# A change to a kernel

A Trainium2 kernel in Tile. Each change is traced through the code before it is run; then its result is given, and at the end why.

## The inputs

From the reference program:

~~~python
D_MODEL = 2048
BATCH = 1
SEQ = 256
DEPTH = 1
GDN_HEADS = 8
GDN_DK = 128
GDN_DV = 128
GDN_CONV = 4
GDN_CHUNK = 64
FOX_HEADS = 8
FOX_DH = 128
FOX_BLOCK = 128
MEM_LEN = 256
MEM_HEADS = 4
MEM_DH = 256
D_FF = 4 * D_MODEL
N_BRANCH = 3
EPS = 1e-6
GDN_QK = GDN_HEADS * GDN_DK
GDN_V = GDN_HEADS * GDN_DV
GDN_QKV = 2 * GDN_QK + GDN_V
FOX_W = FOX_HEADS * FOX_DH
MEM_W = MEM_HEADS * MEM_DH
IN_SPLITS = (GDN_QKV, GDN_V, GDN_HEADS, GDN_HEADS, FOX_W, FOX_W, FOX_W, FOX_HEADS, MEM_W, N_BRANCH * D_MODEL)
D_IN = 2 * GDN_QK + 2 * GDN_V + 2 * GDN_HEADS + 3 * FOX_W + FOX_HEADS + MEM_W + N_BRANCH * D_MODEL
kernel_name = "hybrid_gdn_fox_memory_block"
_drawn_inputs = setup_inputs
def setup_inputs(seed: int = 0) -> dict:
    key = jax.random.key(seed)
    ks = jax.random.split(key, 24)
    L, D = DEPTH, D_MODEL
    nrm = lambda k, shape, fan_in: jax.random.normal(k, shape, jnp.float32) * (fan_in ** -0.5)
    gain = lambda k, shape: 1.0 + 0.02 * jax.random.normal(k, shape, jnp.float32)
    a_log = jnp.log(jax.random.uniform(ks[5], (L, GDN_HEADS), jnp.float32, 1.0, 16.0))
    dt = jnp.exp(jax.random.uniform(ks[6], (L, GDN_HEADS), jnp.float32, np.log(1e-3), np.log(1e-1)))
    dt_bias = dt + jnp.log(-jnp.expm1(-dt))
    return {
        "x": jax.random.normal(ks[0], (BATCH, SEQ, D), jnp.float32),
        "mem": jax.random.normal(ks[1], (BATCH, MEM_LEN, D), jnp.float32),
        "g_mix": gain(ks[2], (L, D)),
        "w_in": nrm(ks[3], (L, D, D_IN), D),
        "conv_w": nrm(ks[4], (L, GDN_CONV, GDN_QKV), GDN_CONV),
        "a_log": a_log,
        "dt_bias": dt_bias,
        "gdn_norm_g": gain(ks[7], (L, GDN_DV)),
        "fox_b_f": jax.random.uniform(ks[8], (L, FOX_HEADS), jnp.float32, 1.0, 4.0),
        "fox_q_norm": gain(ks[9], (L, FOX_DH)),
        "fox_k_norm": gain(ks[10], (L, FOX_DH)),
        "g_mem": gain(ks[11], (L, D)),
        "w_mem_kv": nrm(ks[12], (L, D, 2 * MEM_W), D),
        "mem_q_norm": gain(ks[13], (L, MEM_DH)),
        "mem_k_norm": gain(ks[14], (L, MEM_DH)),
        "w_up_gdn": nrm(ks[15], (L, GDN_V, D), GDN_V),
        "w_up_fox": nrm(ks[16], (L, FOX_W, D), FOX_W),
        "w_up_mem": nrm(ks[17], (L, MEM_W, D), MEM_W),
        "w_out": nrm(ks[18], (L, D, D), D),
        "g_mlp": gain(ks[19], (L, D)),
        "w_ff1": nrm(ks[20], (L, D, D_FF), D),
        "w_ff2": nrm(ks[21], (L, D_FF, D), D_FF),
    }
def setup_inputs(seed=0):
    import zlib
    import numpy as np
    out = dict(_drawn_inputs(seed))
    spreads = {}
    factors = {'g_mix': 4.197,
     'gdn_norm_g': 8.0,
     'fox_q_norm': 8.0,
     'fox_k_norm': 8.0,
     'g_mem': 8.0,
     'mem_q_norm': 8.0,
     'mem_k_norm': 8.0,
     'g_mlp': 3.354}
    for name, (base, spread) in spreads.items():
        noise = np.random.default_rng([zlib.crc32(name.encode()), seed]).standard_normal(out[name].shape)
        drawn = base * np.exp(spread * noise) if base else spread * noise
        out[name] = __import__('jax').numpy.asarray(drawn.astype(out[name].dtype))
    for name, factor in factors.items():
        out[name] = (out[name] * factor).astype(out[name].dtype)
    return out
~~~

## The kernel

This version passes the check below.

~~~python
from contextlib import ExitStack
import numpy as np
import concourse.bass as bass
import concourse.tile as tile
from concourse import mybir
from concourse._compat import with_exitstack
F32 = mybir.dt.float32
F32R = mybir.dt.float32r
AF = mybir.ActivationFunctionType
ALU = mybir.AluOpType
AX = mybir.AxisListType
P = 128
D = 2048
S = 256
KT = D // P
H = 8
DFF = 4 * D
EPS = 1e-6
NEG = -1e30
C_GX, C_GM, C_GL, C_CONV = 0, 16, 32, 48
C_GDN, C_FQ, C_FK, C_MQ, C_MK, C_BIAS, C_ALOG = 144, 145, 146, 147, 149, 151, 152
NPK = 153
K_ID, K_ONE, K_GMASK, K_FMASK, K_M32, K_TBD, K_PBD, K_EV, K_OD, K_RST = (
    0, 128, 256, 640, 1024, 1152, 1156, 1160, 1161, 1162)
NCST = K_RST + 256
N4, N2, NT = 22, 7, 4
NWF, NHI, NLO = 4, 5, 5
XB = 3
PRI = 100
@with_exitstack
def body(ctx: ExitStack, tc: tile.TileContext, I, out, dbg=None):
    nc = tc.nc
    cp = ctx.enter_context(tc.tile_pool(name="cp", bufs=1))
    wp = ctx.enter_context(tc.tile_pool(name="wp", bufs=3))
    s4 = ctx.enter_context(tc.tile_pool(name="s4", bufs=N4))
    s2p = ctx.enter_context(tc.tile_pool(name="s2p", bufs=N2))
    tp = ctx.enter_context(tc.tile_pool(name="tp", bufs=2))
    sp = ctx.enter_context(tc.tile_pool(name="sp", bufs=1))
    pacc = ctx.enter_context(tc.tile_pool(name="pacc", bufs=4, space=bass.MemoryType.PSUM))
    psm = ctx.enter_context(tc.tile_pool(name="psm", bufs=4, space=bass.MemoryType.PSUM))
    dr = ctx.enter_context(tc.tile_pool(name="dr", bufs=1, space=bass.MemoryType.DRAM))
    cnt = [0]
    def nm(s):
        cnt[0] += 1
        return f"{s}{cnt[0]}"
    def t4(name, shape=(P, 4, 256), dt=F32):
        return s4.tile(list(shape), dt, tag="s4", name=nm(name))
    def t2(name, shape=(P, 2, 256), dt=F32):
        return s2p.tile(list(shape), dt, tag="s2", name=nm(name))
    class Blocks:
        def __init__(self, name, n=8, dt=F32):
            self.t = [t4(name, dt=dt) for _ in range(n // 4)]
        def __getitem__(self, k):
            if isinstance(k, slice):
                return self.t[k.start // 4][:, k.start % 4:k.start % 4 + k.stop - k.start, :]
            return self.t[k // 4][:, k % 4, :]
    class Split:
        def __init__(self, name, n=8):
            self.h, self.l = Blocks(name + "h", n, F32R), Blocks(name + "l", n, F32R)
        def __call__(self, k):
            return self.h[k], self.l[k]
    class Pairs:
        def __init__(self, name, n):
            self.t = [t4(name, (P, 2, 2, 256), F32R) for _ in range(n // 2)]
        def __call__(self, k):
            t = self.t[k // 2]
            return t[:, k % 2, 0, :], t[:, k % 2, 1, :]
        def both(self, k):
            return self.t[k // 2][:, k % 2].rearrange("p a t -> p (a t)")
    def sm():
        return psm.tile([P, 512], F32, tag="sm", name=nm("sm"))
    def acc():
        return pacc.tile([P, 512], F32, tag="acc", name=nm("acc"))
    def tap(name, ap):
        if dbg is not None and name in dbg:
            nc.sync.dma_start(dbg[name], ap)
    mm = nc.tensor.matmul
    V, A, G = nc.vector, nc.scalar, nc.gpsimd
    pk = cp.tile([P, NPK], F32, name="pk")
    cst = cp.tile([P, NCST], F32, name="cst")
    nc.sync.dma_start(pk, I["pk"])
    ident = cst[:, K_ID:K_ID + 128]
    ones = cst[:, K_ONE:K_ONE + 128]
    pwt = cp.tile([P, 4], F32, name="pwt")
    for i, e in enumerate((-0.5, 0.5, -1.0)):
        G.memset(pwt[:, i:i + 1], e)
    def power(o, a, e):
        i = {-0.5: 0, 0.5: 1, -1.0: 2}[e]
        q = o.shape[0]
        n = o.shape[1]
        G.tensor_tensor(o, a, pwt[:q, i:i + 1].to_broadcast([q, n]), ALU.pow)
    bg = []
    def spawn(gen):
        bg.append(gen)
        return gen
    def spawn_now(gen):
        next(spawn(gen))
    def tick():
        for g in list(bg):
            if next(g, 0) == 0:
                bg.remove(g)
    def finish(gen):
        while gen in bg:
            if next(gen, 0) == 0:
                bg.remove(gen)
    def wtile(n=2048):
        return wp.tile([P, n], F32, tag="wf", name=nm("wf"), bufs=NWF)
    def split_half(w, i):
        n = w.shape[1] // 2
        c = w[:, i * n:i * n + n]
        hi = wp.tile([P, n], F32R, tag="whi", name=nm("whi"), bufs=NHI)
        lo = wp.tile([P, n], F32R, tag="wlo", name=nm("wlo"), bufs=NLO)
        A.copy(hi, c)
        V.tensor_tensor(lo, c, hi.bitcast(F32), ALU.subtract)
        return hi, lo
    def weights(src, ahead=PRI):
        with tc.high_priority(ahead):
            w = wtile(src.shape[1])
            nc.sync.dma_start(w, src)
            return [split_half(w, i) for i in range(2)]
    def gemm_a(srcs, act, evac, first=None, final=False):
        ps = [acc(), acc()]
        nk = len(srcs) * 4
        for c, src in enumerate(srcs):
            parts = weights(src) if first is None else first[c]
            order = [(k4, tb) for k4 in range(4) for tb in range(2)]
            if final and c == len(srcs) - 1:
                order.sort(key=lambda o: o[1])
            for k4, tb in order:
                k = c * 4 + k4
                xh, xl = act(k)
                wh, wl = (t[:, k4 % 2 * 512:k4 % 2 * 512 + 512] for t in parts[k4 // 2])
                t = slice(tb * 128, tb * 128 + 128)
                mm(ps[tb], xh[:, t], wh, start=(k == 0), stop=False)
                mm(ps[tb], xh[:, t], wl, start=False, stop=False)
                mm(ps[tb], xl[:, t], wh, start=False, stop=(k == nk - 1))
                if final and k == nk - 1:
                    evac(tb, ps[tb])
            tick()
        for tb in range(2):
            if not final:
                with tc.high_priority(PRI + 50):
                    evac(tb, ps[tb])
    def mm3(o, wh, wl, xh, xl, first, last):
        mm(o, wh, xh, start=first, stop=False)
        mm(o, wl, xh, start=False, stop=False)
        mm(o, wh, xl, start=False, stop=last)
    def gemm_b(srcs, act, dst):
        t = t2("lo")
        for f, src in enumerate(srcs):
            ps = acc()
            parts = weights(src)
            for k in range(KT):
                wh, wl = (t_[:, k % 8 * 128:k % 8 * 128 + 128] for t_ in parts[k // 8])
                ops = [(ps, wh, act.both(k)), (ps[:, 0:256], wl, act(k)[0])]
                if k == KT - 1:
                    ops.reverse()
                for i, (o, w, x) in enumerate(ops):
                    mm(o, w, x, start=(k == 0 and i == 0), stop=(k == KT - 1 and i == 1))
            tick()
            A.copy(t[:, f, :], ps[:, 256:512])
            V.tensor_tensor(dst[:, f, :], ps[:, 0:256], t[:, f, :], ALU.add)
    def gemm_b2(srcs, act, dst):
        t = t2("lo")
        ps = [acc(), acc()]
        with tc.high_priority(PRI):
            w = [wtile(src.shape[1]) for src in srcs]
            for w_, src in zip(w, srcs):
                nc.sync.dma_start(w_, src)
            halves = [[split_half(w_, i) for w_ in w] for i in range(2)]
        for k in range(KT):
            ops = []
            for f in range(2):
                wh, wl = (t_[:, k % 8 * 128:k % 8 * 128 + 128] for t_ in halves[k // 8][f])
                ops.append((f, ps[f], wh, act.both(k)))
                ops.append((f, ps[f][:, 0:256], wl, act(k)[0]))
            ops = ops[0::2] + ops[1::2] if k < KT - 1 else ops[1::2] + ops[0::2]
            for i, (f, o, w_, x) in enumerate(ops):
                mm(o, w_, x, start=(k == 0 and i < 2), stop=(k == KT - 1 and i >= 2))
            if k % 8 == 7:
                tick()
        for f in range(2):
            A.copy(t[:, f, :], ps[f][:, 256:512])
            V.tensor_tensor(dst[:, f, :], ps[f][:, 0:256], t[:, f, :], ALU.add)
    def turned(src, n=4):
        a = s2p.tile([P, 4, n, 32], F32, tag="turn", name=nm("ta"), bufs=NT)
        V.transpose(a, src.rearrange("p (c i b) -> p b c i", b=4, i=32))
        d = dr.tile([P, 4, n * 32], F32, tag=f"turn{n}", bufs=4, name=nm("turn"))
        nc.sync.dma_start(d, a.rearrange("p b c r -> p b (c r)"))
        b = s2p.tile([P, 4, n * 32], F32, tag="turn", name=nm("tb"), bufs=NT)
        nc.sync.dma_start(b, d.rearrange("(a q) b x -> (q b) a x", a=4))
        return b.rearrange("p a (c r) -> p c a r", c=n)
    def in_32(ap):
        return ap.rearrange("p c (a r) -> p c a r", a=4)
    def load_T(src, q):
        xt = t4("xt")
        nc.sync.dma_start(xt, src[:, q * 4:q * 4 + 4, :])
        return xt
    def split_scaled(dst, xt, q, gcol, rows=None, ks=range(4)):
        for k in ks:
            g = pk[:, gcol + q * 4 + k:gcol + q * 4 + k + 1]
            h, l = dst(q * 4 + k)
            if rows is None:
                A.activation(h, xt[:, k, :], AF.Copy, scale=g)
                V.scalar_tensor_tensor(l, xt[:, k, :], g, h.bitcast(F32), ALU.mult, ALU.subtract)
            else:
                V.scalar_tensor_tensor(xt[:, k, :], xt[:, k, :], g, rows, ALU.mult, ALU.mult)
                A.copy(h, xt[:, k, :])
                V.tensor_tensor(l, xt[:, k, :], h.bitcast(F32), ALU.subtract)
    def row_stats(name, src):
        ss = sp.tile([P, 2, 2], F32, name=nm(name))
        for tb in range(2):
            for i in range(2):
                xt = t4("xs", (P, 1024))
                nc.sync.dma_start(xt, src[tb][:, i * 1024:i * 1024 + 1024])
                A.activation(xt, xt, AF.Square, accum_out=ss[:, tb, i:i + 1])
            yield 1
        st = sp.tile([P, 2], F32, name=nm(name))
        V.tensor_reduce(st, ss, AX.X, ALU.add)
        V.tensor_scalar(st, st, 1.0 / D, EPS, ALU.mult, ALU.add)
        power(rstd[name], st, -0.5)
        yield 1
    rstd = {n: sp.tile([P, 2], F32, name="rstd_" + n) for n in ("m", "x")}
    rstd_m, rstd_x = rstd["m"], rstd["x"]
    rbc = cp.tile([P, 256], F32, name="rbc")
    mact, hact = Split("m", 16), Pairs("h", 16)
    xt0, w0 = t4("xt"), wtile()
    first = [[]]
    for i in range(2):
        nc.sync.dma_start(xt0[:, 2 * i:2 * i + 2, :], I["memT"][:, 2 * i:2 * i + 2, :])
        nc.sync.dma_start(w0[:, i * 1024:i * 1024 + 1024], I["w_kv"][0, 0][:, i * 1024:i * 1024 + 1024])
    for i in range(2):
        split_scaled(mact, xt0, 0, C_GM, ks=(2 * i, 2 * i + 1))
        first[0].append(split_half(w0, i))
    for q in range(1, 4):
        split_scaled(mact, load_T(I["memT"], q), q, C_GM)
        first.append(weights(I["w_kv"][0, q], 0))
    def prep_x():
        nc.sync.dma_start(cst, I["cst"])
        yield 1
        for _ in row_stats("m", I["mem"]):
            yield 1
        for _ in row_stats("x", I["x"]):
            yield 1
        pr = sm()
        for tb in range(2):
            dg = tp.tile([P, 128], F32, tag="dg", name=nm("dg"), bufs=1)
            V.tensor_scalar(dg, ident, rstd_x[:, tb:tb + 1], None, ALU.mult)
            mm(pr[:, tb * 128:tb * 128 + 128], ones, dg, start=True, stop=True)
        A.copy(rbc, pr[:, :256])
        yield 1
        for q in range(4):
            xt = load_T(I["xT"], q)
            for i in range(2):
                split_scaled(hact, xt, q, C_GX, rbc, ks=(2 * i, 2 * i + 1))
                yield 1
    gq = cp.tile([P, 3], F32, name="gq")
    V.tensor_scalar(gq[:, 0:1], pk[:, C_FQ:C_FQ + 1], 128 ** -0.5, None, ALU.mult)
    V.tensor_scalar(gq[:, 1:3], pk[:, C_MQ:C_MQ + 2], 256 ** -0.5, None, ALU.mult)
    def head_scale(ps, rs, nh, dh, f2):
        sc = {} if rs is None else {"scale": rs}
        f = tp.tile([P, 4], F32, tag="hnf", name=nm("hnf"), bufs=4)
        sq = t2("sq", (P, 512))
        if nh == 2:
            for h in range(2):
                A.activation(sq[:, h * dh:h * dh + dh], ps[:, h * dh:h * dh + dh], AF.Square, **sc,
                             accum_out=f[:, h:h + 1])
        else:
            A.activation(sq, ps, AF.Square, **sc)
            V.tensor_reduce(f[:, :nh], sq.rearrange("p (h d) -> p h d", h=nh), AX.X, ALU.add)
        V.tensor_scalar(f[:, :nh], f[:, :nh], 1.0 / dh, EPS, ALU.mult, ALU.add)
        power(f2, f[:, :nh], -0.5)
        if rs is not None:
            V.tensor_scalar(f2, f2, rs, None, ALU.mult)
    def heads_T(n, dst, tb, gains):
        pt = turned(n)
        yield 1
        yield 1
        ng = len(gains)
        for gi, g in enumerate(gains):
            A.activation(in_32(dst[:, gi:4:ng, tb * 128:tb * 128 + 128]), pt[:, gi:4:ng], AF.Copy, scale=g)
    def key_T(ps, rs, nh, dh, dst, tb, gains):
        f2 = tp.tile([P, 4], F32, tag="hnf2", name=nm("hnf2"), bufs=4)[:, :nh]
        head_scale(ps, rs, nh, dh, f2)
        n = t2("hn", (P, 512))
        V.tensor_tensor(n.rearrange("p (h d) -> p h d", h=nh), ps.rearrange("p (h d) -> p h d", h=nh),
                        f2.unsqueeze(2).to_broadcast([P, nh, dh]), ALU.mult)
        yield 1
        yield from heads_T(n, dst, tb, gains)
    def query_T(ps, rs, nh, dh, dst, tb, gains, f2):
        head_scale(ps, rs, nh, dh, f2)
        yield from heads_T(ps, dst, tb, gains)
    def split(o_h, o_l, ps):
        A.copy(o_h, ps)
        V.tensor_tensor(o_l, ps, o_h.bitcast(F32), ALU.subtract)
    kTm = [t4("kTm") for _ in range(2)]
    vm = [t4("vm", (P, 2, 512)) for _ in range(2)]
    bg_prep = spawn(prep_x())
    for g in range(2):
        def ev(tb, ps, g=g):
            spawn_now(key_T(ps, rstd_m[:, tb:tb + 1], 2, 256, kTm[g], tb,
                            [pk[:, C_MK + i:C_MK + i + 1] for i in range(2)]))
        gemm_a([I["w_kv"][g, c] for c in range(4)], mact, ev, first if g == 0 else None)
    for g in range(2):
        def ev(tb, ps, g=g):
            A.activation(vm[g][:, tb, :], ps, AF.Copy, scale=rstd_m[:, tb:tb + 1])
        gemm_a([I["w_kv"][2 + g, c] for c in range(4)], mact, ev)
    finish(bg_prep)
    qTm = [t4("qTm") for _ in range(2)]
    fqm = sp.tile([P, 2, 4], F32, name="fqm")
    oM = Split("oM")
    def mem_attn(h):
        pl = sm()
        for tb in range(2):
            for d in range(2):
                c = h % 2 * 2 + d
                mm(pl[:, tb * 256:tb * 256 + 256], qTm[h // 2][:, c, tb * 128:tb * 128 + 128],
                   kTm[h // 2][:, c, :], start=(d == 0), stop=(d == 1))
        L = t2("Lm", (P, 2, 2, 128))
        small = lambda n: tp.tile([P, 2], F32, tag=n, name=nm(n))
        mx, sv, rs = small("mmx"), small("msv"), small("mrs")
        V.tensor_reduce(mx, pl.rearrange("p (b k) -> p b k", b=2), AX.X, ALU.max, negate=True)
        V.tensor_tensor(mx, mx, fqm[:, :, h], ALU.mult)
        for tb in range(2):
            c = slice(tb * 256, tb * 256 + 256)
            A.activation(L[:, :, tb, :], pl[:, c].rearrange("p (b k) -> p b k", b=2), AF.Exp,
                         bias=mx[:, tb:tb + 1], scale=fqm[:, tb, h:h + 1], accum_out=sv[:, tb:tb + 1])
        V.reciprocal(rs, sv)
        for tb in range(2):
            V.tensor_scalar(L[:, :, tb, :], L[:, :, tb, :], rs[:, tb:tb + 1], None, ALU.mult)
        yield 1
        pt = turned(L.rearrange("p b c k -> p (b c k)"))
        yield 1
        yield 1
        pT = t2("pTm", (P, 512))
        A.copy(in_32(pT.rearrange("p (c t) -> p c t", c=4)), pt)
        yield 1
        po = sm()
        for d in range(2):
            for kb in range(2):
                w = h % 2 * 256 + d * 128
                mm(po[:, d * 256:d * 256 + 256], vm[h // 2][:, kb, w:w + 128],
                   pT[:, kb * 256:kb * 256 + 256], start=(kb == 0), stop=(kb == 1))
        split(oM.h[2 * h:2 * h + 2], oM.l[2 * h:2 * h + 2], po.rearrange("p (a t) -> p a t", a=2))
    def mem_heads():
        for h in range(4):
            for _ in mem_attn(h):
                yield 1
            yield 1
    NR = 96
    E = []
    colb = sp.tile([P, 2, 8], F32, name="colb")
    colc = sp.tile([P, 2, 8], F32, name="colc")
    colt = sp.tile([P, 8, 6], F32, name="colt")
    d_row = dr.tile([16, 256], F32, name="d_row")
    def head_scalars():
        pssm = sm()
        wsm = weights(I["w_small"])
        for k in range(KT):
            wh, wl = (t[:, k % 8 * NR:k % 8 * NR + NR] for t in wsm[k // 8])
            mm3(pssm[:NR, :256], wh, wl, *hact(k), k == 0, k == KT - 1)
        rows = [t4("rows", (NR, 4, 256)) for _ in range(2)]
        t_, e_, u_, w_ = (rows[0][:, i, :] for i in range(4))
        r_, mn, bc = (rows[1][:, i, :] for i in range(3))
        beta, cum = bc[0:32], bc
        V.memset(bc[32:64], 0.0)
        V.tensor_scalar(t_, pssm[:NR, :256], pk[:NR, C_BIAS:C_BIAS + 1], None, ALU.add)
        A.activation(e_, t_, AF.Abs)
        A.activation(e_, e_, AF.Exp, scale=-1.0)
        V.tensor_scalar(u_, e_, 1.0, None, ALU.add)
        V.reciprocal(r_, u_)
        V.scalar_tensor_tensor(w_, u_, -1.0, e_, ALU.add, ALU.subtract)
        V.tensor_tensor(w_, w_, r_, ALU.mult)
        A.activation(e_, u_, AF.Ln)
        V.tensor_tensor(w_, e_, w_, ALU.subtract)
        V.tensor_scalar(mn, t_, 0.0, None, ALU.min)
        A.activation(beta, mn[0:32, :], AF.Exp)
        V.tensor_tensor(beta, beta, r_[0:32, :], ALU.mult)
        V.tensor_tensor(mn[64:96, :], mn[64:96, :], w_[64:96, :], ALU.subtract)
        V.tensor_tensor_scan(cum[64:96, :], ones[64:96, 0:1].to_broadcast([32, 256]), mn[64:96, :], 0.0,
                             ALU.mult, ALU.add)
        ea = sp.tile([64, 1], F32, name="ea")
        A.activation(ea[32:64, :], pk[32:64, C_ALOG:C_ALOG + 1], AF.Exp)
        V.tensor_scalar(t_[32:64, :], t_[32:64, :], 0.0, None, ALU.max)
        V.tensor_tensor(w_[32:64, :], w_[32:64, :], t_[32:64, :], ALU.add)
        V.tensor_scalar(w_[32:64, :], w_[32:64, :], ea[32:64, :], -1.0, ALU.mult, ALU.mult)
        gam = t2("gam", (64, 4, 64))
        gam_f = gam.rearrange("p c t -> p (c t)")
        V.tensor_tensor_scan(gam_f[32:64, :], cst[32:64, K_RST:K_RST + 256], w_[32:64, :], 0.0, ALU.mult, ALU.add)
        yield 1
        g_ = gam[32:64]
        gt = sp.tile([64, 4, 1], F32, name="gt")
        V.tensor_copy(gt[32:64], gam[32:64, :, 63:64])
        ct = t4("ct", (64, 4, 4, 64))
        V.memset(ct[32:64], 0.0)
        for c in range(4):
            V.tensor_scalar(ct[32:64, c, c, :], g_[:, c, :], -1.0, None, ALU.mult)
            if c < 3:
                V.tensor_scalar(ct[32:64, c + 1, c, :], g_[:, c, :], -1.0, gt[32:64, c, :], ALU.mult, ALU.add)
        for d in (2, 3):
            for c in range(4 - d):
                V.tensor_scalar(ct[32:64, c + d, c, :], ct[32:64, c + d - 1, c, :], gt[32:64, c + d - 1, :], None,
                                ALU.add)
        ct_f = ct.rearrange("p a c t -> p a (c t)")
        nc.sync.dma_start(d_row[0:8, :], gam_f[32:40, :])
        nc.sync.dma_start(d_row[8:16, :], cum[64:72, :])
        yield 1
        pcol, pct = sm(), sm()
        for tb in range(2):
            nc.tensor.transpose(pcol[:, tb * NR:tb * NR + NR], bc[:, tb * 128:tb * 128 + 128], ident[0:NR, 0:NR])
        for i, (tb, c) in enumerate(((0, 0), (0, 1), (0, 2), (0, 3), (1, 2), (1, 3))):
            nc.tensor.transpose(pct[:, i * 8:i * 8 + 8], ct_f[32:40, c, tb * 128:tb * 128 + 128],
                                ident[32:40, 32:40])
        pc2 = pcol[:, 0:2 * NR].rearrange("p (b r) -> p b r", b=2)
        V.tensor_copy(colb, pc2[:, :, 0:8])
        V.tensor_copy(colc, pc2[:, :, 64:72])
        V.tensor_copy(colt.rearrange("p h s -> p s h"), pct[:, 0:48].rearrange("p (s h) -> p s h", s=6))
    def decay(hf):
        mk = cst[:, K_GMASK:K_GMASK + 384]
        gb = t4("gb")
        nc.sync.dma_start(gb, d_row[hf * 4:hf * 4 + 4, :].partition_broadcast(P))
        e = (t4("Ea", (P, 4, 4, 64)), t2("Eb", (P, 4, 2, 64)))
        yield 1
        for b, (s0, s1) in enumerate(((0, 4), (4, 6))):
            n = (s1 - s0) * 64
            V.tensor_tensor(e[b].rearrange("p h s t -> p h (s t)"), gb[:, :, 256 - n:256],
                            mk[:, s0 * 64:s1 * 64].unsqueeze(1).to_broadcast([P, 4, n]), ALU.add)
            V.tensor_tensor(e[b], e[b], colt[:, hf * 4:hf * 4 + 4, s0:s1].unsqueeze(3).to_broadcast(
                [P, 4, s1 - s0, 64]), ALU.add)
            yield 1
        for b in range(2):
            A.activation(e[b], e[b], AF.Exp)
        E.append([t.rearrange("p h s t -> p h (s t)") for t in e])
    oA = []
    o_tok = [None, None]
    zt = []
    def conv_pair(xp, ft0, dst, then):
        y = t2("cy")
        for f in range(2):
            cw = lambda i: pk[:, C_CONV + (ft0 + f) * 4 + i:C_CONV + (ft0 + f) * 4 + i + 1]
            A.activation(y[:, f, :], xp[:, f, 1:257], AF.Copy, scale=cw(0))
            for i in range(1, 4):
                V.scalar_tensor_tensor(y[:, f, :], xp[:, f, 1 + i:257 + i], cw(i), y[:, f, :], ALU.mult, ALU.add)
        yield 1
        A.activation(dst, y, AF.Silu)
        for _ in then():
            yield 1
    def gdn_gemm(hf):
        kT, qT = t4("kT"), t4("qT")
        vt = t4("vt", (P, 2, 4, 128))
        sums = tp.tile([P, 2, 2, 4], F32, tag="sums", name=nm("sums"))
        nk = tp.tile([P, 2, 4], F32, tag="nk", name=nm("nk"))
        sc = tp.tile([P, 2, 4], F32, tag="sc", name=nm("sc"))
        rq = tp.tile([P, 2, 4], F32, tag="rq", name=nm("rq"))
        flat = lambda t: t.rearrange("p b h -> p (b h)")
        st = dict(kT=kT, qT=qT, vt=vt, rq=rq, sc=sc)
        def squares(w, pr_):
            def then():
                d = (kT, qT)[w][:, pr_ * 2:pr_ * 2 + 2, :]
                sq = t2("ksq")
                A.activation(sq, d, AF.Square)
                yield 1
                pss = sm()
                for f in range(2):
                    for tb in range(2):
                        mm(pss[:, tb * 2 + f:tb * 2 + f + 1], sq[:, f, tb * 128:tb * 128 + 128], ones[:, 0:1],
                           start=True, stop=True)
                V.tensor_scalar(sums[:, w, :, pr_ * 2:pr_ * 2 + 2],
                                pss[:, 0:4].rearrange("p (b f) -> p b f", b=2), EPS, None, ALU.add)
                if pr_ == 1 and w == 0:
                    power(flat(nk), flat(sums[:, 0]), 0.5)
                    power(flat(sc), flat(sums[:, 0]), -1.0)
                    V.tensor_tensor(sc, sc, colb[:, :, hf * 4:hf * 4 + 4], ALU.mult)
                if pr_ == 1 and w == 1:
                    power(flat(rq), flat(sums[:, 1]), -0.5)
                    V.tensor_scalar(rq, rq, 128 ** -0.5, None, ALU.mult)
            return then
        def values(vT, pr_):
            def then():
                pv = turned(vT.rearrange("p f t -> p (f t)"))
                yield 1
                yield 1
                for f in range(2):
                    for tb in range(2):
                        h = pr_ * 2 + f
                        V.tensor_scalar(vt[:, tb, h, :].rearrange("p (a r) -> p a r", a=4), pv[:, f * 2 + tb],
                                        nk[:, tb, h:h + 1], None, ALU.mult)
            return then
        last = None
        for w, base in ((0, 8), (1, 0), (2, 16)):
            for pr_ in range(2):
                ft0 = base + hf * 4 + pr_ * 2
                xp = tp.tile([P, 2, 260], F32, tag="xp", name=nm("xp"), bufs=2)
                V.memset(xp[:, :, 0:4], 0.0)
                gemm_b([I["w_qkv"][ft0], I["w_qkv"][ft0 + 1]], hact, xp[:, :, 4:260])
                if w < 2:
                    dst, then = (kT, qT)[w][:, pr_ * 2:pr_ * 2 + 2, :], squares(w, pr_)
                else:
                    vT = t2("vT")
                    dst, then = vT, values(vT, pr_)
                last = spawn(conv_pair(xp, ft0, dst, then))
        return st, last
    NB, NU = 8, 32
    def gdn_chain(hf, st):
        kT, qT, vt, rq, sc = (st[n] for n in ("kT", "qT", "vt", "rq", "sc"))
        Eh = E[hf]
        Mt = (t4("Mta"), t2("Mtb", (P, 4, 128)))
        At = (t4("Ata"), t2("Atb", (P, 4, 128)))
        def products(dst, rhs, heads):
            for h in heads:
                p = sm()
                mm(p[:, 0:256], kT[:, h, 0:128], rhs[:, h, :], start=True, stop=True)
                mm(p[:, 256:384], kT[:, h, 128:256], rhs[:, h, 128:256], start=True, stop=True)
                for tb, (a0, a1) in enumerate(((0, 256), (256, 384))):
                    V.scalar_tensor_tensor(dst[tb][:, h, :], p[:, a0:a1], sc[:, tb, h:h + 1], Eh[tb][:, h, :],
                                           ALU.mult, ALU.mult)
        for hs in ((0, 1), (2, 3)):
            products(Mt, kT, hs)
            yield 1
        dM = dr.tile([2, 4, P, 32], F32, tag="dM", bufs=2, name=nm("dM"))
        for b in range(4):
            q = slice(b * 32, b * 32 + 32)
            for tb in range(2):
                nc.sync.dma_start(dM[tb, :, q, :].rearrange("h j i -> j h i"), Mt[tb][q, :, q])
        Mu = t4("Mu", (NU, 32, 32))
        nc.sync.dma_start(Mu, dM.rearrange("t h (b j) i -> (t h b) j i", b=4))
        X = t4("X", (NU, 32, 32))
        G.memset(X, 0.0)
        G.memset(X.rearrange("p a b -> p (a b)")[:, 0:1024:33], 1.0)
        for hs in ((0, 1), (2, 3)):
            products(At, qT, hs)
            yield 1
        for j in range(31):
            n = 31 - j
            t = tp.tile([NU, 256], F32, tag="Xt", name=nm("Xt"), bufs=1)[:, 0:n * (j + 1)].rearrange(
                "p (i c) -> p i c", i=n)
            V.tensor_tensor(t, Mu[:, j, j + 1:32].unsqueeze(2).to_broadcast([NU, n, j + 1]),
                            X[:, j:j + 1, 0:j + 1].to_broadcast([NU, n, j + 1]), ALU.mult)
            V.tensor_tensor(X[:, j + 1:32, 0:j + 1], X[:, j + 1:32, 0:j + 1], t, ALU.subtract)
            if j % XB == XB - 1:
                yield 1
        dX = dr.tile([NU, 1024], F32, tag="dX", bufs=2, name=nm("dX"))
        nc.sync.dma_start(dX, X.rearrange("p i c -> p (i c)"))
        Tc, TTc = (t2(n, (P, NB, 32)) for n in ("Tc", "TTc"))
        nc.sync.dma_start(Tc, dX.rearrange("(u b) (i c) -> (b i) u c", b=4, c=32))
        Ms = t4("Ms", (P, 2, 4, 128))
        for tb in range(2):
            G.tensor_tensor(Ms[:, tb], Mt[tb][:, :, 0:128],
                            cst[:, K_M32:K_M32 + 128].unsqueeze(1).to_broadcast([P, 4, 128]), ALU.mult)
        yield 1
        V.transpose(TTc.rearrange("p u c -> p (u c)"), Tc.rearrange("p u c -> p (u c)"))
        TTbd = t4("TTbd", (P, NB, 4, 32))
        V.tensor_tensor(TTbd, TTc.unsqueeze(2).to_broadcast([P, NB, 4, 32]),
                        cst[:, K_TBD:K_TBD + 4].unsqueeze(1).unsqueeze(3).to_broadcast([P, NB, 4, 32]), ALU.mult)
        yield 1
        p1 = sm()
        for u in range(NB):
            mm(p1[:, u * 32:u * 32 + 32], Ms[:, u // 4, u % 4, :], Tc[:, u, :], start=True, stop=True)
        Pc = t2("Pc", (P, NB, 32))
        A.copy(Pc, p1[:, 0:256].rearrange("p (u c) -> p u c", u=NB))
        Pbd = t4("Pbd", (P, NB, 4, 32))
        V.tensor_tensor(Pbd, Pc.unsqueeze(2).to_broadcast([P, NB, 4, 32]),
                        cst[:, K_PBD:K_PBD + 4].unsqueeze(1).unsqueeze(3).to_broadcast([P, NB, 4, 32]), ALU.mult)
        yield 1
        p2 = sm()
        for u in range(NB):
            mm(p2[:, u * 32:u * 32 + 32], Pbd[:, u].rearrange("p a c -> p (a c)"), TTc[:, u, :], start=True, stop=True)
        TT = t4("TT", (P, NB, 4, 32))
        p2v = p2[:, 0:256].rearrange("p (u c) -> p u c", u=NB)
        for hv in range(2):
            q = slice(hv * 64, hv * 64 + 64)
            G.memset(TT[q, :, 2 - 2 * hv:4 - 2 * hv, :], 0.0)
            V.tensor_scalar(TT[q, :, 2 * hv, :], TTc[q], cst[q, K_EV:K_EV + 1], None, ALU.mult)
            V.scalar_tensor_tensor(TT[q, :, 2 * hv + 1, :], TTc[q], cst[q, K_OD:K_OD + 1], p2v[q],
                                   ALU.mult, ALU.subtract)
        TTf = TT.rearrange("p u a c -> p u (a c)")
        yield 1
        hc = lambda h: slice(h * 128, h * 128 + 128)
        v4 = lambda p: p.rearrange("p (h d) -> p h d", h=4)
        us = []
        for tb in range(2):
            vb = vt[:, tb]
            if tb == 1:
                pm = sm()
                for h in range(4):
                    mm(pm[:, hc(h)], Mt[0][:, h, 128:256], us[0][:, h, :], start=True, stop=True)
                V.tensor_tensor(vb, vb, v4(pm), ALU.subtract)
                yield 1
            pa = sm()
            for h in range(4):
                mm(pa[0:64, hc(h)], TTf[0:64, tb * 4 + h, 0:64], vb[0:64, h, :], start=True, stop=True)
            ua = t2("ua", (P, 4, 128))
            A.copy(ua[0:64], v4(pa)[0:64])
            yield 1
            pb = sm()
            for h in range(4):
                mm(pb[:, hc(h)], Mt[tb][0:64, h, 0:128], ua[0:64, h, :], start=True, stop=True)
            V.tensor_tensor(vb[64:128], vb[64:128], v4(pb)[64:128], ALU.subtract)
            yield 1
            pu = sm()
            for h in range(4):
                mm(pu[:, hc(h)], TTf[:, tb * 4 + h, :], vb[:, h, :], start=True, stop=True)
            u = t2("u", (P, 4, 128))
            A.copy(u, v4(pu))
            us.append(u)
            yield 1
        u0, u1 = us
        o = t4("o_tok", (P, 2, 4, 128))
        oss = tp.tile([P, 2, 4], F32, tag="oss", name=nm("oss"))
        junk = tp.tile([P, 128], F32, tag="oj", name=nm("oj"), bufs=1)
        p9s = []
        for tb in range(2):
            p9 = sm()
            for h in range(4):
                mm(p9[:, hc(h)], At[0][:, h, tb * 128:tb * 128 + 128], u0[:, h, :], start=True, stop=(tb == 0))
                if tb == 1:
                    mm(p9[:, hc(h)], At[1][:, h, :], u1[:, h, :], start=False, stop=True)
            p9s.append(p9)
            for h in range(4):
                A.activation(junk, p9[:, hc(h)], AF.Square, scale=rq[:, tb, h:h + 1], accum_out=oss[:, tb, h:h + 1])
        V.tensor_scalar(oss, oss, 1.0 / 128, EPS, ALU.mult, ALU.add)
        fr = tp.tile([P, 2, 4], F32, tag="fr", name=nm("fr"))
        power(fr.rearrange("p b h -> p (b h)"), oss.rearrange("p b h -> p (b h)"), -0.5)
        V.tensor_tensor(fr, fr, rq, ALU.mult)
        yield 1
        for tb in range(2):
            V.tensor_tensor(o[:, tb], v4(p9s[tb]), fr[:, tb, :].unsqueeze(2).to_broadcast([P, 4, 128]), ALU.mult)
        while len(zt) <= hf:
            yield 1
        V.tensor_tensor(o, o, zt[hf].rearrange("p b (h d) -> p b h d", h=4), ALU.mult)
        yield 1
        while len(oA) <= hf:
            oA.append(Split("oA", 4))
        pts = [turned(o[:, tb].rearrange("p h d -> p (h d)")) for tb in range(2)]
        yield 1
        yield 1
        for tb in range(2):
            t = slice(tb * 128, tb * 128 + 128)
            oh, ol = (in_32(x.t[0][:, :, t]) for x in (oA[hf].h, oA[hf].l))
            gcol = pk[:, C_GDN:C_GDN + 1]
            A.activation(oh, pts[tb], AF.Copy, scale=gcol)
            for c in range(4):
                V.scalar_tensor_tensor(ol[:, c], pts[tb][:, c], gcol, oh[:, c].bitcast(F32), ALU.mult, ALU.subtract)
            yield 1
    oB = []
    FS = ((0, 128), (128, 384))
    def fox_gemm(g):
        qT, kT, v = t4("qTf"), t4("kTf"), t4("vf", (P, 2, 512))
        fq = tp.tile([P, 2, 4], F32, tag="fqf", name=nm("fqf"))
        def ev_q(tb, ps):
            spawn_now(query_T(ps, None, 4, 128, qT, tb, [gq[:, 0:1]], fq[:, tb, :]))
        def ev_k(tb, ps):
            spawn_now(key_T(ps, None, 4, 128, kT, tb, [pk[:, C_FK:C_FK + 1]]))
        def ev_v(tb, ps):
            A.copy(v[:, tb, :], ps)
        for i, ev in enumerate((ev_q, ev_k, ev_v)):
            gemm_a([I["w_fox"][2 * i + g, c] for c in range(4)], hact, ev)
        return qT, kT, v, fq
    def fox_attn(g, qT, kT, v, fq):
        oB.append(Split("oB", 4))
        cum_bc = t4("cum_bc")
        nc.sync.dma_start(cum_bc, d_row[8 + g * 4:12 + g * 4, :].partition_broadcast(P))
        fmask = cst[:, K_FMASK:K_FMASK + 384]
        yield 1
        for hp_ in range(2):
            L = tp.tile([P, 2, 384], F32, tag="Lf", name=nm("Lf"), bufs=2)
            for f in range(2):
                h = hp_ * 2 + f
                pl = sm()
                mm(pl[:, 0:128], qT[:, h, 0:128], kT[:, h, 0:128], start=True, stop=True)
                mm(pl[:, 128:384], qT[:, h, 128:256], kT[:, h, :], start=True, stop=True)
                for tb, (a0, a1) in enumerate(FS):
                    c = g * 4 + h
                    V.scalar_tensor_tensor(L[:, f, a0:a1], fmask[:, a0:a1], colc[:, tb, c:c + 1],
                                           cum_bc[:, h, 0:a1 - a0], ALU.add, ALU.subtract)
                    V.scalar_tensor_tensor(L[:, f, a0:a1], pl[:, a0:a1], fq[:, tb, h:h + 1], L[:, f, a0:a1],
                                           ALU.mult, ALU.add)
            yield 1
            small = lambda n: tp.tile([P, 2, 2], F32, tag=n, name=nm(n))
            mx, sv, rs = small("fmx"), small("fsv"), small("frs")
            for b, (a0, a1) in enumerate(FS):
                V.tensor_reduce(mx[:, :, b:b + 1], L[:, :, a0:a1], AX.X, ALU.max, negate=True)
            for f in range(2):
                for b, (a0, a1) in enumerate(FS):
                    A.activation(L[:, f, a0:a1], L[:, f, a0:a1], AF.Exp, bias=mx[:, f, b:b + 1],
                                 accum_out=sv[:, f, b:b + 1])
            V.reciprocal(rs, sv)
            for f in range(2):
                for b, (a0, a1) in enumerate(FS):
                    V.tensor_scalar(L[:, f, a0:a1], L[:, f, a0:a1], rs[:, f, b:b + 1], None, ALU.mult)
            yield 1
            pts = [turned(L[:, f, :], 3) for f in range(2)]
            yield 1
            yield 1
            pTs = []
            for f in range(2):
                pT = t2("pTf", (P, 384))
                A.copy(in_32(pT.rearrange("p (c t) -> p c t", c=3)), pts[f])
                pTs.append(pT)
            yield 1
            po = sm()
            for f in range(2):
                h = hp_ * 2 + f
                mm(po[:, f * 256:f * 256 + 256], v[:, 0, h * 128:h * 128 + 128], pTs[f][:, 0:256],
                   start=True, stop=False)
                mm(po[:, f * 256 + 128:f * 256 + 256], v[:, 1, h * 128:h * 128 + 128], pTs[f][:, 256:384],
                   start=False, stop=True)
            hs = slice(hp_ * 2, hp_ * 2 + 2)
            split(oB[g].h[hs], oB[g].l[hs], po.rearrange("p (a t) -> p a t", a=2))
            yield 1
    y, yT = [], []
    def tok_tiles(name):
        t = [[t4(name, (P, 1024)) for _ in range(2)] for _ in range(2)]
        return lambda tb, g: t[tb][g // 2][:, g % 2 * 512:g % 2 * 512 + 512]
    def gate(br, g, dst):
        def ev(tb, ps):
            A.activation(dst(tb), ps, AF.Sigmoid)
        gemm_a([I["w_gate"][br * 4 + g, c] for c in range(4)], hact, ev)
    def y_T(tb, g):
        pt = turned(y[0](tb, g))
        yield 1
        yield 1
        t = slice(tb * 128, tb * 128 + 128)
        split(in_32(yT[0].h.t[g][:, :, t]), in_32(yT[0].l.t[g][:, :, t]), pt)
        yield 1
    def up(br, g, act, gt, last=False):
        def ev(tb, ps):
            ys = y[0](tb, g)
            if gt is None:
                V.tensor_tensor(ys, ps, ys, ALU.mult)
                return
            V.tensor_tensor(gt[tb], ps, gt[tb], ALU.mult)
            V.tensor_tensor(ys, ys, gt[tb], ALU.add)
            if last:
                spawn_now(y_T(tb, g))
        gemm_a([I["w_up"][br, g, c] for c in range(2)], act, ev)
    def combine(br, act, last):
        for g in range(4):
            gt = [tp.tile([P, 512], F32, tag="gt", name=nm("gt"), bufs=2) for _ in range(2)]
            gate(br, g, lambda tb: gt[tb])
            up(br, g, act, gt, last)
    for g in range(2):
        def ev(tb, ps, g=g):
            spawn_now(query_T(ps, None, 2, 256, qTm[g], tb, [gq[:, 1 + i:2 + i] for i in range(2)],
                              fqm[:, tb, 2 * g:2 * g + 2]))
        gemm_a([I["w_mq"][g, c] for c in range(4)], hact, ev)
    hs_gen = spawn(head_scalars())
    next(hs_gen)
    spawn(mem_heads())
    def decays():
        while hs_gen in bg:
            yield 1
        for hf in range(2):
            for _ in decay(hf):
                yield 1
    dec = spawn(decays())
    st0, last0 = gdn_gemm(0)
    def chain_after(hf, st, last):
        while last in bg or len(E) <= hf:
            yield 1
        for _ in gdn_chain(hf, st):
            yield 1
    c0 = spawn(chain_after(0, st0, last0))
    st1, last1 = gdn_gemm(1)
    c1 = spawn(chain_after(1, st1, last1))
    for g in range(2):
        ztile = t4("zt", (P, 2, 512))
        def ev(tb, ps, ztile=ztile):
            A.activation(ztile[:, tb, :], ps, AF.Silu)
        gemm_a([I["w_z"][g, c] for c in range(4)], hact, ev)
        zt.append(ztile)
    f0 = fox_gemm(0)
    a0 = spawn(fox_attn(0, *f0))
    y.append(tok_tiles("y"))
    for g in range(4):
        gate(0, g, lambda tb: y[0](tb, g))
    finish(c0)
    finish(c1)
    for g in range(4):
        up(0, g, lambda k: oA[k // 4](k % 4), None)
    f1 = fox_gemm(1)
    a1 = spawn(fox_attn(1, *f1))
    combine(2, oM, False)
    finish(a0)
    finish(a1)
    yT.append(Split("y", 16))
    combine(1, lambda k: oB[k // 4](k % 4), True)
    xcol = tok_tiles("x2")
    for tb in range(2):
        for i in range(4):
            nc.sync.dma_start(xcol(tb, i), I["x"][tb][:, i * 512:i * 512 + 512])
    s2 = sp.tile([P, 2, 4], F32, name="s2")
    h2 = Pairs("h2", 16)
    def x2_T(tb, g):
        xs = xcol(tb, g)
        if g < 3:
            pt = turned(xs)
            yield 1
            yield 1
            pts = [pt[:, c] for c in range(4)]
            wide = lambda ap: ap.rearrange("p (a r) -> p a r", a=4)
        else:
            pt = sm()
            for c in range(4):
                nc.tensor.transpose(pt[:, c * 128:c * 128 + 128], xs[:, c * 128:c * 128 + 128], ident)
            pts = [pt[:, c * 128:c * 128 + 128] for c in range(4)]
            wide = lambda ap: ap
        for c in range(4):
            k = g * 4 + c
            t = slice(tb * 128, tb * 128 + 128)
            gc = pk[:, C_GL + k:C_GL + k + 1]
            o_h, o_l = (wide(b_[:, t]) for b_ in h2(k))
            A.activation(o_h, pts[c], AF.Copy, scale=gc)
            V.scalar_tensor_tensor(o_l, pts[c], gc, o_h.bitcast(F32), ALU.mult, ALU.subtract)
        junk = t2("sq", (P, 512))
        A.activation(junk, xs, AF.Square, accum_out=s2[:, tb, g:g + 1])
        yield 1
    for g in range(4):
        def ev(tb, ps, g=g):
            xs = xcol(tb, g)
            V.tensor_tensor(xs, xs, ps, ALU.add)
            (spawn_now if g < 3 else spawn)(x2_T(tb, g))
        gemm_a([I["w_out"][g, c] for c in range(4)], yT[0], ev)
    tick()
    s2s = sp.tile([P, 2], F32, name="s2s")
    V.tensor_reduce(s2s, s2, AX.X, ALU.add)
    V.tensor_scalar(s2s, s2s, 1.0 / D, EPS, ALU.mult, ALU.add)
    r2 = sp.tile([P, 2], F32, name="r2")
    V.reciprocal(r2, s2s)
    for q in range(4):
        u = Split("u", 16)
        for fp in range(8):
            r = t2("fr")
            gemm_b2([I["w_ff1"][q * 16 + fp * 2 + i] for i in range(2)], h2, r)
            A.activation(r, r, AF.Relu)
            V.tensor_tensor(r, r, r, ALU.mult)
            sl = slice(fp * 2, fp * 2 + 2)
            split(u.h[sl], u.l[sl], r)
        for g in range(4):
            def ev(tb, ps, g=g):
                xs = xcol(tb, g)
                n = 256 if q == 3 and g == 3 else 512
                for i in range(0, 512, n):
                    V.scalar_tensor_tensor(xs[:, i:i + n], ps[:, i:i + n], r2[:, tb:tb + 1], xs[:, i:i + n],
                                           ALU.mult, ALU.add)
                    if q == 3:
                        nc.sync.dma_start(out[tb * 128:tb * 128 + 128, g * 512 + i:g * 512 + i + n], xs[:, i:i + n])
            gemm_a([I["w_ff2"][g, q * 4 + c] for c in range(4)], u, ev, final=(q == 3 and g == 3))
def constants():
    c = np.zeros((P, NCST), np.float32)
    p = np.arange(P)
    c[:, K_ID:K_ID + 128] = np.eye(P)
    c[:, K_ONE:K_ONE + 128] = 1.0
    i = np.arange(256)
    c[:, K_GMASK:K_GMASK + 256] = np.where(p[:, None] > i[None, :], NEG, 0.0)
    c[:, K_GMASK + 256:K_GMASK + 384] = np.where(p[:, None] > i[None, :128], NEG, 0.0)
    c[:, K_FMASK:K_FMASK + 128] = np.where(i[None, :128] > p[:, None], NEG, 0.0)
    c[:, K_FMASK + 128:K_FMASK + 384] = np.where(i[None, :] > p[:, None] + 128, NEG, 0.0)
    jb, ib = p[:, None] // 32, np.arange(128)[None, :] // 32
    c[:, K_M32:K_M32 + 128] = (jb % 2 == 0) & (ib == jb + 1)
    b4 = np.arange(4)[None, :]
    c[:, K_TBD:K_TBD + 4] = b4 == jb
    c[:, K_PBD:K_PBD + 4] = (jb % 2 == 1) & (b4 == jb - 1)
    c[:, K_EV] = p // 32 % 2 == 0
    c[:, K_OD] = p // 32 % 2 == 1
    c[:, K_RST:K_RST + 256] = i[None, :] % 64 != 0
    return c
def prep(inp):
    f = {k: np.asarray(v) for k, v in inp.items()}
    w = f["w_in"][0]
    def blk_a(w):
        K, N = w.shape
        return np.ascontiguousarray(
            w.reshape(K // 512, 4, 128, N // 512, 512).transpose(3, 0, 2, 1, 4)).reshape(N // 512, K // 512, P, 2048)
    def blk_b(w):
        K, N = w.shape
        return np.ascontiguousarray(
            w.reshape(K // 128, 128, N // 128, 128).transpose(2, 1, 0, 3)).reshape(N // 128, P, K)
    def xT(x):
        return np.ascontiguousarray(x.reshape(256, 16, 128).transpose(2, 1, 0))
    x, mem = f["x"][0], f["mem"][0]
    sm = np.zeros((D, 96), np.float32)
    sm[:, 0:8] = w[:, 4096:4104]
    sm[:, 32:40] = w[:, 4104:4112]
    sm[:, 64:72] = w[:, 7184:7192]
    pk = np.zeros((P, NPK), np.float32)
    col = lambda v: v.reshape(-1, P).T
    pk[:, C_GX:C_GX + 16] = col(f["g_mix"][0])
    pk[:, C_GM:C_GM + 16] = col(f["g_mem"][0])
    pk[:, C_GL:C_GL + 16] = col(f["g_mlp"][0])
    pk[:, C_CONV:C_CONV + 96] = f["conv_w"][0].reshape(4, 24, P).transpose(2, 1, 0).reshape(P, 96)
    pk[:, C_GDN:C_GDN + 1] = col(f["gdn_norm_g"][0])
    pk[:, C_FQ:C_FQ + 1] = col(f["fox_q_norm"][0])
    pk[:, C_FK:C_FK + 1] = col(f["fox_k_norm"][0])
    pk[:, C_MQ:C_MQ + 2] = col(f["mem_q_norm"][0])
    pk[:, C_MK:C_MK + 2] = col(f["mem_k_norm"][0])
    pk[32:40, C_BIAS] = f["dt_bias"][0]
    pk[64:72, C_BIAS] = f["fox_b_f"][0]
    pk[32:40, C_ALOG] = f["a_log"][0]
    return {
        "x": np.ascontiguousarray(x.reshape(2, P, D)),
        "mem": np.ascontiguousarray(mem.reshape(2, P, D)),
        "xT": xT(x), "memT": xT(mem),
        "pk": pk, "cst": constants(),
        "w_small": np.ascontiguousarray(sm.reshape(16, P, 96).transpose(1, 0, 2)).reshape(P, 16 * 96),
        "w_qkv": blk_b(w[:, 0:3072]),
        "w_z": blk_a(w[:, 3072:4096]),
        "w_fox": blk_a(w[:, 4112:7184]),
        "w_mq": blk_a(w[:, 7192:8216]),
        "w_gate": blk_a(w[:, 8216:14360]),
        "w_kv": blk_a(f["w_mem_kv"][0]),
        "w_up": np.stack([blk_a(f[n][0]) for n in ("w_up_gdn", "w_up_fox", "w_up_mem")]),
        "w_out": blk_a(f["w_out"][0]),
        "w_ff1": blk_b(f["w_ff1"][0]),
        "w_ff2": blk_a(f["w_ff2"][0]),
    }
def kernel(**inputs):
    import concourse.bacc as bacc
    from concourse.bass_utils import run_bass_kernel_spmd
    arrays = prep(inputs)
    nc = bacc.Bacc("TRN2", target_bir_lowering=False, num_devices=1)
    aps = {k: nc.dram_tensor(k, v.shape, F32, kind="ExternalInput").ap() for k, v in arrays.items()}
    out = nc.dram_tensor("out", (S, D), F32, kind="ExternalOutput").ap()
    with tile.TileContext(nc) as tc:
        body(tc, aps, out)
    r = run_bass_kernel_spmd(nc, [arrays], core_ids=[0])
    return r.results[0]["out"].reshape(1, S, D)
~~~

## The check

Each version is built for the chip and then run in the instruction-level simulator with its race detector on. The run must end, and the outputs must be finite and agree with the reference within bounds. A version can fail by a data race, a semaphore race, a deadlock, NaN or inf, wrong values, a read of memory that it has not written, or a refusal by the build. The simulator fills memory that was never written with NaN and refuses most reads of bytes that still belong to an earlier tile. Tile gives a tile its slot at its first write; tiles of one tag take their slots in the order in which the code first writes them, while other ready work may be reordered; a deadlock over slots is found when the kernel is built.

## Change 1, to the kernel above

~~~diff
--- before.py
+++ after.py
@@ -23,7 +23,7 @@
 K_ID, K_ONE, K_GMASK, K_FMASK, K_M32, K_TBD, K_PBD, K_EV, K_OD, K_RST = (
     0, 128, 256, 640, 1024, 1152, 1156, 1160, 1161, 1162)
 NCST = K_RST + 256
-N4, N2, NT = 22, 7, 4
+N4, N2, NT = 23, 5, 4
 NWF, NHI, NLO = 4, 5, 5
 XB = 3
 PRI = 100
~~~

### Trace

1. The diff has one hunk: `N4, N2, NT = 22, 7, 4` becomes `23, 5, 4`. Tag "s4" (pool `s4`) goes from 22 to 23 slots, and tag "s2" (pool `s2p`) from 7 to 5. Tag "turn", also in `s2p`, keeps 4. No shape, index, PSUM bank or semaphore line is edited.

2. Space. The largest "s4" tile is P x 4 x 256 fp32, 4096 bytes a partition. The largest "s2" tile is P x 2 x 256 fp32, 2048 bytes. The change is +4096 - 2 x 2048 = 0 bytes, so the total is unchanged. The extra "s4" slot only loosens that tag.

3. The question left is whether five "s2" slots can carry the tiles that must be live together. First writes follow code order, and code order follows `tick()`, which steps every generator once in `bg` order. Count ticks from the start of `gdn_gemm(0)`: each `gemm_b` gives 2, so each `gdn_gemm` gives 12.

4. First trips. `mem_heads` writes `Lm` at tick 1. `decays` leaves its wait at tick 2, writes `Eb` of half 0 at tick 4 and `Eb` of half 1 at tick 7. The last `conv_pair` of half 0 is spawned after tick 12: `cy` at 13, `vT` at 14, a bare yield at 15, its end at 16. `c0` stands after it in `bg`, so `while last in bg` lets go at tick 16. By the same count `c1`, spawned after tick 24, enters its chain at tick 28. `E` has two entries by tick 8, so `len(E) <= hf` does not hold it.

5. Middle, ticks 16 to 19. `Mtb` of c0 is written at 16 and `Atb` at 18. Does this already stick? At 18 the live tiles are Eb0, Eb1, Mtb0, `cy` and `lo`. `cy` goes with `A.activation(dst, y, AF.Silu)` into `kT`; `lo` goes with the `V.tensor_tensor(dst[:, f, :], ...)` of f = 1. Neither needs a later "s2" tile, so Atb0 gets its slot. Eb0 is released by the second `products(At, qT, hs)` at 19, which needs only `sm` tiles and tiles already placed.

6. Ticks 23 to 26. A `cy` for values needs `vT`, a later "s2" tile. Live at 24: Eb1, Mtb0, Atb0, `cy`, `lo`. `lo` is released by its own GEMM, `vT` takes that slot, `cy` goes, and `turned` releases `vT`. This closes.

7. Chain steps after its start. Steps 1 and 2 are `products(Mt, ...)`, and 3 and 4 are `products(At, ...)`. The loop over j yields at j = 2, 5, ..., 29 with `XB = 3`, ten yields, which are steps 5 to 14. Step 15 runs j = 30 and writes `Tc` by `nc.sync.dma_start(Tc, ...)`. Step 16 writes `TTc`. For c0 these are ticks 30 and 31. For c1, step 1 (Mtb1) is tick 28 and step 3 (Atb1) is tick 30. `c0` precedes `c1` in `bg`, so the order is Mtb1, Tc0, Atb1, TTc0.

8. Live when Atb1 asks for its slot:
   - Eb1: read by c1's At products, which write `dst[tb]`, Atb1 itself, for tb = 1.
   - Mtb0: read up to `Mt[tb][0:64, h, 0:128]` with tb = 1, tick 39, behind `ua` and `u` tiles.
   - Atb0: read by `At[1][:, h, :]` at tick 41, behind `u1`.
   - Mtb1: read late in c1.
   - Tc0: read by `V.transpose(TTc...)`, whose output TTc0 is first written after Atb1, and by `p1`.

   That is five of five, and each release waits on Atb1 or on a tile behind it in the order. Nothing frees a slot, and reordering other ready work does not help, because every releasing instruction needs one of the blocked tiles.

9. Does it depend on the exact tick? If Atb1 came before Tc0, Eb1 would go after step 4 of c1, leaving Mtb0, Atb0, Mtb1, Atb1. Tc0 would then take the fifth slot, and its transpose needs TTc0 as a sixth. The same circle closes. Only a c1 starting after c0's inverse would avoid it, and step 4 shows a 12-tick offset against 15 steps.

10. With seven slots the sequence Eb1, Mtb0, Atb0, Mtb1, Tc0, Atb1, TTc0 fits exactly, after which c1's step 4 releases Eb1. This agrees with the version before passing.

11. Remaining places. `fox_attn`, `mem_attn`, `gemm_b2` and `x2_T` hold only short-lived "s2" tiles, two or three at a time. They matter less than step 8.

12. Forecast: the build should find a deadlock over the "s2" slots, at the first write of c1's `Atb`, on every schedule that keeps the first-write order. No numeric or race fault comes before it.

Verdict before the run: it deadlocks (chance of passing: 4 in 100).

### Result

The version deadlocked.

~~~text
DeadlockException: Deadlock detected!
Tile Atb582_3131 (needed by I-3263, InstTensorScalarPtr from kernel.py::515) is waiting for a slot of tag 's2' of pool 's2p' (bufs=5); all of that tag's slots are held by Atb435_2354, Eb302_1633, Mtb433_2352, Mtb580_3129, Tc605_3239.
Tile sm626_3350 (needed by I-3351, InstMatmult from kernel.py::558) is waiting for a slot of tag 'sm' of pool 'psm' (bufs=4); all of that tag's slots are held by sm611_3259, sm612_3264, sm619_3306, sm620_3311.
Tile acc687_3612 (needed by I-3624, InstMatmult from kernel.py::134) is waiting for a slot of tag 'acc' of pool 'pacc' (bufs=4); all of that tag's slots are held by acc586_3145, acc587_3146, acc636_3378, acc637_3379.
Tile whi711_3721 (needed by I-3723, InstTensorCopy from kernel.py::113) is waiting for a slot of tag 'whi' of pool 'wp' (bufs=5); all of that tag's slots are held by whi690_3616, whi692_3620, whi699_3665, whi701_3669, whi709_3717.
Tile wf767_3966 (needed by I-3967, InstDMACopy from kernel.py::119) is waiting for a slot of tag 'wf' of pool 'wp' (bufs=4); all of that tag's slots are held by wf708_3715, wf717_3764, wf737_3834, wf757_3918.
If the tiles on a line above must be live at the same time, raise bufs= for their tag or give some of them another tag.
  line 924, in kernel: with tile.TileContext(nc) as tc:
~~~

## Trying a fix

Step 8 found this: with bufs=5, `Atb582` waits behind its five named holders: Eb302, Mtb433, Atb435, Mtb580, Tc605. Two 2048-byte places are missing outside "s2"; tag "gt" has exactly two, unused until `combine`, after both chains. `Mtb` fits there at no space.

~~~diff
--- before.py
+++ after.py
@@ -505,5 +505,5 @@
         kT, qT, vt, rq, sc = (st[n] for n in ("kT", "qT", "vt", "rq", "sc"))
         Eh = E[hf]
-        Mt = (t4("Mta"), t2("Mtb", (P, 4, 128)))
+        Mt = (t4("Mta"), tp.tile([P, 4, 128], F32, tag="gt", name=nm("Mtb"), bufs=2))
         At = (t4("Ata"), t2("Atb", (P, 4, 128)))
         def products(dst, rhs, heads):
~~~

Eb1, Atb0, Tc0, Atb1 and TTc0 now fill five slots exactly; c1's step 4 then frees Eb1. Near tick 41, code order would hold Atb0, Atb1, u0, two `hn` tiles and u1, six in all. Each `hn` needs only its transpose, independent of u1, so reordering should free one. Space is unchanged, and `combine` gets "gt" after the last `Mtb` read. The tick 41 squeeze is the main risk. Chance of passing: 90 in 100.

The patched version passed the check.

The pass confirms that the five remaining "s2" slots suffice once both `Mtb` tiles are outside; the patched version was not run on a chip. The patch cures the fault and keeps 23 and 5. It gives up the independence of "gt": `combine`'s first tiles now reuse the places of `Mtb` and wait for its last reads. `Atb` looks like an equal candidate for "gt", untested. How the six-tile squeeze was resolved is not shown. The try counts two missing places, which is what the change took from "s2"; at the blocked write of c1's `Atb` one more place would be enough by the code.

## Why change 1 failed

The deciding rule is in the check text and step 8: tiles of one tag are first written in the order of the code, and when every slot is held and each release waits on the blocked tile or on a tile behind it in the order, nothing frees a slot. Before the change, two further slots carried both chains' tiles past the point where chain 1's `products(At, qT, hs)` frees half 1's `Eb`.

On a chip. The build stops while the instructions are being ordered, so no program exists and nothing reaches a chip.

The trace in hindsight. Step 8 decided it, and the tick counts of steps 4 and 7 recount correctly. Step 9 is false in "Only a c1 starting after c0's inverse would avoid it". With a start at tick 34, `Atb` of c1 comes at 36, when half 1's `Eb`, c0's `Mtb` and `Atb`, `u0` and c1's `Mtb` fill five slots, and c0's `Mtb` waits on a later `ua`; it sticks again (not run). Step 10's "fits exactly" holds in code order; by the code, six would pass that point, since c1's step 4 needs no new "s2" tile and can free `Eb` before `TTc` takes a slot. The failing run bore out step 12's forecast of where the build stops, and the patched version passed.

To carry over. When a slot count of a shared tag is lowered, list in first-write order the long-lived tiles of interleaved generators that share it, and wherever a new first write finds every slot held, check that some holder's remaining readers need neither that tile nor a later one of that tag, directly or through the work they wait for. An unchanged byte total says nothing about this.
